# A change to a kernel

A Trainium2 kernel in raw Bass. Each change is traced through the code before it is run; then its result is given, and at the end why.

## The inputs

From the reference program:

~~~python
D_MODEL = 1024
BATCH = 1
SEQ = 256
DEPTH = 1
DEC_BATCH = 1
DEC_SEQ = 1024
PAST_LEN = 128
GRID_W = 64
Q_BLOCK = 128
ROPE_THETA = 10000.0
NORM_EPS = 1e-6
GQA_HEADS = 8
GQA_KV_HEADS = 2
GQA_HEAD_DIM = 64
MLA_HEADS = 8
MLA_Q_RANK = 256
MLA_KV_RANK = 128
MLA_NOPE_DIM = 64
MLA_ROPE_DIM = 32
MLA_V_DIM = 64
GQA_WIDTH = GQA_HEADS * GQA_HEAD_DIM
MLA_WIDTH = MLA_HEADS * MLA_V_DIM
MIX_WIDTH = GQA_WIDTH + MLA_WIDTH
IN_SPLITS = (GQA_WIDTH, GQA_KV_HEADS * GQA_HEAD_DIM, GQA_KV_HEADS * GQA_HEAD_DIM, MLA_Q_RANK, MLA_KV_RANK, MLA_ROPE_DIM)
IN_WIDTH = sum(IN_SPLITS)
D_FF = -(-8 * D_MODEL // (3 * 256)) * 256
kernel_name = 'hymba_gqa_mla_deepnorm_adaln_encoder'
_drawn_inputs = setup_inputs
def setup_inputs(seed: int = 0) -> dict:
    key = jax.random.key(seed)
    ks = jax.random.split(key, 24)
    beta = (8.0 * DEPTH) ** -0.25
    def dense(k, shape, fan_in, mult=1.0):
        return jax.random.normal(k, shape, jnp.float32) * (fan_in ** -0.5) * mult
    def gain(k, n):
        return 1.0 + 0.1 * jax.random.normal(k, (DEPTH, n), jnp.float32)
    def bias(k, n):
        return 0.02 * jax.random.normal(k, (DEPTH, n), jnp.float32)
    return {
        'x_prompt': jax.random.normal(ks[0], (BATCH, SEQ, D_MODEL), jnp.float32),
        'x_sample': jax.random.normal(ks[1], (DEC_BATCH, DEC_SEQ, D_MODEL), jnp.float32),
        'c_prompt': jax.random.normal(ks[2], (BATCH, D_MODEL), jnp.float32),
        'c_sample': jax.random.normal(ks[3], (DEC_BATCH, D_MODEL), jnp.float32),
        'w_ada': dense(ks[4], (DEPTH, D_MODEL, 6 * D_MODEL), D_MODEL, 0.5),
        'b_ada': bias(ks[5], 6 * D_MODEL),
        'w_in': dense(ks[6], (DEPTH, D_MODEL, IN_WIDTH), D_MODEL),
        'gqa_q_norm': gain(ks[7], GQA_HEAD_DIM),
        'gqa_k_norm': gain(ks[8], GQA_HEAD_DIM),
        'mla_q_norm': gain(ks[9], MLA_Q_RANK),
        'w_uq': dense(ks[10], (DEPTH, MLA_Q_RANK, MLA_HEADS * (MLA_NOPE_DIM + MLA_ROPE_DIM)), MLA_Q_RANK),
        'mla_kv_norm': gain(ks[11], MLA_KV_RANK),
        'w_ukv': dense(ks[12], (DEPTH, MLA_KV_RANK, MLA_HEADS * (MLA_NOPE_DIM + MLA_V_DIM)), MLA_KV_RANK),
        'grp_norm_a': gain(ks[13], GQA_WIDTH),
        'grp_norm_b': gain(ks[14], MLA_WIDTH),
        'w_out': dense(ks[15], (DEPTH, MIX_WIDTH, D_MODEL), MIX_WIDTH, beta),
        'ln1_g': gain(ks[16], D_MODEL),
        'ln1_b': bias(ks[17], D_MODEL),
        'w_gate': dense(ks[18], (DEPTH, D_MODEL, D_FF), D_MODEL),
        'w_up': dense(ks[19], (DEPTH, D_MODEL, D_FF), D_MODEL),
        'w_down': dense(ks[20], (DEPTH, D_FF, D_MODEL), D_FF, beta),
        'ln2_g': gain(ks[21], D_MODEL),
        'ln2_b': bias(ks[22], D_MODEL),
    }
def setup_inputs(seed=0):
    import zlib
    import numpy as np
    out = dict(_drawn_inputs(seed))
    spreads = {}
    factors = {'b_ada': 3.548,
     'gqa_q_norm': 8.0,
     'gqa_k_norm': 8.0,
     'mla_q_norm': 8.0,
     'mla_kv_norm': 4.025,
     'grp_norm_a': 5.232,
     'grp_norm_b': 5.749,
     'ln1_b': 2.883,
     'ln2_b': 2.851}
    for name, (base, spread) in spreads.items():
        noise = np.random.default_rng([zlib.crc32(name.encode()), seed]).standard_normal(out[name].shape)
        drawn = base * np.exp(spread * noise) if base else spread * noise
        out[name] = __import__('jax').numpy.asarray(drawn.astype(out[name].dtype))
    for name, factor in factors.items():
        out[name] = (out[name] * factor).astype(out[name].dtype)
    return out
~~~

## The kernel

This version passes the check below. Parts that the changes do not touch are left out, as marked.

~~~python
import concourse.bass as bass
from concourse import mybir
from contextlib import ExitStack
F32 = mybir.dt.float32
F32R = mybir.dt.float32r
ALU = mybir.AluOpType
ACT = mybir.ActivationFunctionType
AX = mybir.AxisListType
P = 128
D = 1024
KT = D // P
S_PROMPT, S_SAMPLE = 256, 1024
TOK = S_PROMPT + S_SAMPLE
NT = TOK // P
NTP = S_PROMPT // P
EPS = 1e-6
HA, KVA, DA = 8, 2, 64
# ... lines 18 to 26 left out
BANKS_H = [(0, 384), (384, 768), (768, W_IN)]
# ... lines 28 to 30 left out
NP = NT // 2
# ... lines 32 to 36 left out
    def __init__(self, eng, sem, start=0):
        self.eng, self.sem, self.n = eng, sem, start
# ... lines 39 to 47 left out
    def sem(self, name):
        found = self.sems.enter_context(self.nc.semaphore(name))
        if self.sems is not self.ctx:
            self.first.append(found)
        return found
# ... lines 53 to 58 left out
def encoder_layer(nc, ins, outs):
    ctx = ExitStack()
    with ctx:
# ... lines 62 to 68 left out
        parts = lambda name, shape: [k.dram(f"{name}_{s}_rows", shape) for s in ("hi", "lo")]
# ... lines 70 to 78 left out
        k.sum_rows = k.dram("x_sums_rows", [P, 4, NP - 1, 512])
# ... lines 80 to 85 left out
        with nc.Block() as block:
            head_slots(k)
            k.sems = first_sems
            with ExitStack() as weights, ExitStack() as early:
                k.wuq = [k.sb(weights, f"w_uq_{s}", [P, RQ // P, HM * DM], F32R) for s in ("hi", "lo")]
                k.wukv = [k.sb(weights, f"w_ukv_{s}", [P, HM * (NOPE + VD)], F32R) for s in ("hi", "lo")]
                k.win = [k.sb(weights, f"w_in_{s}", [P, KT, W_IN], F32R) for s in ("hi", "lo")]
# ... lines 93 to 98 left out
            with ExitStack() as weights:
                k.wo = [k.sb(weights, f"w_out_{s}", [P, KT, D], F32R) for s in ("hi", "lo")]
# ... lines 101 to 113 left out
def head_slots(k):
# ... lines 115 to 121 left out
    k.vs = [nc.alloc_sbuf_tensor_at(f"v_{h}", [P, QK_RING, NT, VD + 2], F32R, offset=k.qk_at + QK_RING * 4 * TOK * 4 + m * V_BYTES)
            for m, h in enumerate(("hi", "lo"))]
# ... lines 124 to 127 left out
def load_first_head(k, eng):
# ... lines 129 to 134 left out
    for jobs, done in ((approx, k.first_in[0]), (exact, k.first_in[1])):
        for dst, src in jobs:
            eng.dma_start(dst.bitcast(F32), src).then_inc(done, 16)
def copy_first_head(k, eng, t, q_hi, q_lo, k_hi, k_lo):
# ... lines 139 to 143 left out
    for jobs, done in ((approx, k.first_in[0]), (exact, k.first_in[1])):
        for dst, src in jobs:
            eng.dma_start(dst.bitcast(F32), src.bitcast(F32)).then_inc(done, 16)
# ... lines 147 to 149 left out
    for dst, src in [(qa[1][0:DA, :], head(q_hi)), (qa[1][DA:P, :], head(q_lo)), (qb[1][0:DA, :], head(q_hi))]:
# ... lines 151 to 171 left out
def modulation(k, stage, block):
# ... lines 173 to 212 left out
    def split_hi(act, m):
        raw, hi = pieces[m][1:3]
        act.wait_ge(raw_in[m % 4], 16 * (m // 4 + 1))
        act.activation(hi, raw, ACT.Copy).then_inc(hi_done, 1)
    def split_lo(dve, m):
        raw, hi, lo = pieces[m][1:4]
        dve.wait_ge(hi_done, m + 1)
        dve.tensor_tensor(lo, raw, hi, ALU.subtract).then_inc(lo_done, 1)
# ... lines 221 to 227 left out
    def _(pool):
# ... lines 229 to 232 left out
        for m, (src, raw, hi, lo) in enumerate(pieces):
# ... lines 234 to 248 left out
def projections(k, stage, block):
# ... lines 250 to 264 left out
    u = [sb(f"u_{s}", [P, 2, KT, P], F32R) for s in ("hi", "lo")]
# ... lines 266 to 274 left out
    lath = [sb(f"latents_t_{s}", [P, 3, P], F32R) for s in ("hi", "lo")]
# ... lines 276 to 282 left out
    va_s = [sb(f"va_{s}", [P, KVA * DA], F32R) for s in ("hi", "lo")]
    vm_s = [sb(f"vm_{s}", [P, HM * VD], F32R) for s in ("hi", "lo")]
# ... lines 285 to 326 left out
    for t, after, part in ((A, 3, LAT), (A, 3, QK), (B, 3, LAT), (B, 3, QK), (A - 1, 4, MLA), (A, 4, MLA), (B, 4, MLA)):
        order += [(t + after, g) for g in part]
    number = {ng: m for m, ng in enumerate(order)}
    def all_stored(eng):
        grouped_stored(eng)
        for done in (out_v, out_qm, out_kn, out_vm):
            eng.wait_ge(done, 32 * NT)
# ... lines 334 to 339 left out
    def all_read(eng):
        eng.wait_ge(t_ready, len(order))
        eng.wait_ge(kv_ready, 2 * NT)
        for done in (vm_lo, qm_roped, qk_ready, lat_ready, lath_ready):
            eng.wait_ge(done, NT)
# ... lines 345 to 352 left out
    def _(sp):
# ... lines 354 to 366 left out
        def store(dst, src, done):
            for d, x in zip(dst, src):
                sp.dma_start(d, x).then_inc(done, 16)
# ... lines 370 to 421 left out
    def _(pe):
# ... lines 423 to 429 left out
        def h_bank(t, b):
            lo, hi = BANKS_H[b]
            if t >= 1:
                pe.wait_ge(h_free, 3 * (t - 1) + b + 1)
            out = bank(k, 2 + b)[:, 0:hi - lo]
            for j in range(KT):
                mm = three(pe, out, [u[0][:, t % 2, j, :], u[1][:, t % 2, j, :]],
                           [w[:, j, lo:hi] for w in k.win], j == 0, j == KT - 1)
            mm.then_inc(h_ready, 1)
        def h_first():
            for j in range(KT):
                pe.wait_ge(k.lo_done, j + 1)
                for b, (lo, hi) in enumerate(BANKS_H):
                    mm = three(pe, bank(k, 2 + b)[:, 0:hi - lo], [u[0][:, 0, j, :], u[1][:, 0, j, :]],
                               [w[:, j, lo:hi] for w in k.win], j == 0, j == KT - 1)
# ... lines 445 to 519 left out
    def _(act):
# ... lines 521 to 526 left out
        def h_copy(t, m):
            lo, hi = BANKS_H[m]
# ... lines 529 to 533 left out
            act.activation(hs[:, t % 2, lo:hi], bank(k, 2 + m)[:, 0:hi - lo], ACT.Copy).then_inc(h_free, 1)
# ... lines 535 to 537 left out
        def mla_hi(t):
            act.wait_ge(t_free, number[t + 4, 7] + 1)
            q, qh, kn, knh = mla_tr(t)
            act.activation(qh, q, ACT.Copy).then_inc(qm_hi, 1)
            act.activation(knh, kn, ACT.Copy).then_inc(kn_hi, 1)
        def vm_high(t):
# ... lines 544 to 546 left out
            act.activation(vm_s[0][:, :], kvs[:, t % 2, 1, :], ACT.Copy).then_inc(vm_hi, 1)
        def va_high(t):
# ... lines 549 to 551 left out
            act.activation(va_s[0][:, :], hs[:, t % 2, C_VA:C_QL], ACT.Copy).then_inc(va_hi, 1)
        def take_latents(t):
# ... lines 554 to 556 left out
            act.activation(latf[:, :, :], src[:, 0:3 * P].rearrange("p (q c) -> p q c", c=P), ACT.Copy).then_inc(t_free, 1)
        def take_grouped(t):
# ... lines 559 to 562 left out
            act.activation(q, src.rearrange("p (q c) -> p q c", c=P), ACT.Copy).then_inc(t_free, 1)
# ... lines 564 to 566 left out
            act.activation(kt[:, 0, :], src[:, 0:P], ACT.Copy).then_inc(uf_ready, 1)
            act.activation(kt[0:ROPE, 1, :], src[0:ROPE, P:2 * P], ACT.Copy).then_inc(t_free, 1)
            act.wait_ge(t_free, number[t + 3, 4] + 1)
            act.activation(qh, q, ACT.Copy).then_inc(q_hi, 1)
            act.activation(kh[:, 0, :], kt[:, 0, :], ACT.Copy).then_inc(uf_ready, 1)
            act.activation(kh[0:ROPE, 1, :], kt[0:ROPE, 1, :], ACT.Copy).then_inc(k_hi, 1)
        def take_q(t):
            for half in range(2):
# ... lines 575 to 577 left out
                act.activation(qms[:, t % 2, half * 4 * DM:(half + 1) * 4 * DM], bank(k, 6 + half)[:, 0:4 * DM], ACT.Copy).then_inc(qm_free, 1)
        def take_mla(t):
# ... lines 580 to 582 left out
            for g in range(2):
                src = take(t + 4, 5 + g)
                act.activation(q_out[:, 4 * g:4 * g + 4, :], src[0:DM, :].rearrange("p (q c) -> p q c", c=P), ACT.Copy).then_inc(t_free, 1)
# ... lines 586 to 588 left out
            act.activation(k_out, src.rearrange("p (q c) -> p q c", c=P), ACT.Copy).then_inc(t_free, 1)
        def take_kv(t):
            for half in range(2):
# ... lines 592 to 594 left out
                act.activation(kvs[:, t % 2, half, :], bank(k, 6 + half)[:, :], ACT.Copy).then_inc(kv_free, 1)
# ... lines 596 to 599 left out
        for n in TURNS:
# ... lines 601 to 620 left out
            if n < NT:
# ... lines 622 to 624 left out
                act.activation(u[0][:, n % 2, :, :], uf[:, :, :], ACT.Copy).then_inc(u_hi, 1)
# ... lines 626 to 686 left out
    def _(pool):
# ... lines 688 to 695 left out
        def va_low(t):
# ... lines 697 to 699 left out
            pool.tensor_tensor(va_s[1][:, :], hs[:, t % 2, C_VA:C_QL], va_s[0][:, :], ALU.subtract).then_inc(va_lo, 1)
        def vm_low(t):
# ... lines 702 to 704 left out
            pool.tensor_tensor(vm_s[1][:, :], kvs[:, t % 2, 1, :], vm_s[0][:, :], ALU.subtract).then_inc(vm_lo, 1)
        def mla_low(t):
            q, qh, kn, knh = mla_tr(t)
            pool.wait_ge(qm_hi, t + 1)
            pool.tensor_tensor(q.bitcast(F32R), q, qh, ALU.subtract).then_inc(qm_lo, 1)
            pool.wait_ge(kn_hi, t + 1)
            pool.tensor_tensor(kn.bitcast(F32R), kn, knh, ALU.subtract).then_inc(kn_lo, 1)
# ... lines 712 to 729 left out
        for dst, src in grouped(B):
# ... lines 731 to 746 left out
        for dst, src in zip(k.vs, k.va):
# ... lines 748 to 750 left out
    def _(dve):
        link = Link(dve, dv)
        def rope(out, x, cos, sin, heads, w, tmp):
            c2 = cos[:, None, None, :].to_broadcast([P, heads, 2, w])
            s1 = sin[:, None, :].to_broadcast([P, heads, w])
            link(dve.tensor_tensor(tmp[:, :, 0:w], x[:, :, w:2 * w], s1, ALU.mult))
            link(dve.tensor_tensor(tmp[:, :, w:2 * w], x[:, :, 0:w], s1, ALU.mult))
            link(dve.tensor_tensor(x.rearrange("p h (a c) -> p h a c", a=2), x.rearrange("p h (a c) -> p h a c", a=2), c2, ALU.mult))
            link(dve.tensor_tensor(out[:, :, 0:w], x[:, :, 0:w], tmp[:, :, 0:w], ALU.subtract))
# ... lines 760 to 777 left out
        def x_hat(t):
# ... lines 779 to 783 left out
            dve.tensor_scalar(xh[:, t % 2, :], xt[:, t % 2, :], mv[:, t % 2, 0:1], std[:, t % 2, :], ALU.subtract, ALU.mult).then_inc(xhat_ready, 1)
# ... lines 785 to 801 left out
        def split_latents(t):
# ... lines 803 to 806 left out
            dve.tensor_tensor(lath[1][:, :, :], latf[:, :, :], lath[0][:, :, :], ALU.subtract).then_inc(lath_ready, 1)
# ... lines 808 to 831 left out
        def low(x, hi):
            return dve.tensor_tensor(x.bitcast(F32R), x, hi, ALU.subtract)
# ... lines 834 to 852 left out
        for n in TURNS:
# ... lines 854 to 865 left out
            if n < NT:
                dve.wait_ge(u_hi, n + 1)
                dve.tensor_tensor(u[1][:, n % 2, :, :], uf[:, :, :], u[0][:, n % 2, :, :], ALU.subtract).then_inc(u_ready, 1)
# ... lines 869 to 895 left out
def attention(k, stage, block):
# ... lines 897 to 909 left out
    ph = [sb(f"p_{s}", [P, PS, 1024], F32R) for s in ("hi", "lo")]
# ... lines 911 to 914 left out
    on = sb("o_head", [P, 2, NT, VD])
# ... lines 916 to 990 left out
        before = m - 3 if m < ITEMS else m - 1
        if before >= 0:
            eng.wait_ge(a_free, before + 1)
    def load(eng, g):
# ... lines 995 to 997 left out
        if gqa(g):
            hi, lo = (x[g * DA:(g + 1) * DA, :] for x in k.qa_t)
            jobs = [(qs[0][s][0:DA, :], hi), (qs[0][s][DA:P, :], lo), (qs[1][s][0:DA, :], hi)]
# ... lines 1001 to 1003 left out
        for dst, src in jobs:
# ... lines 1005 to 1011 left out
        if gqa(g):
            hi, lo = (x[n * DA:(n + 1) * DA, :] for x in k.ka_t)
            jobs = [(ks[0][s][0:DA, :], hi), (ks[0][s][DA:P, :], hi), (ks[1][s][0:DA, :], lo)]
# ... lines 1015 to 1021 left out
        for dst, src in jobs:
# ... lines 1023 to 1025 left out
        for dst, src in zip(vs, values):
            eng.dma_start(dst[:, s, :, 0:VD].bitcast(F32), rows(src)).then_inc(v_in[s], 16)
    @block.sync
    def _(sp):
        for g in range(1, H):
            sp.wait_ge(m_row, g + 1)
            if g == CLEAR_AT:
                for done in k.first:
                    sp.sem_clear(done)
# ... lines 1035 to 1215 left out
    def _(act):
        def exp(g, u):
# ... lines 1218 to 1228 left out
            act.activation(ph[0][:, c % PS, 0:w], pf[:, c % PS, 0:w], ACT.Copy).then_inc(p_hi, 1)
        def take_outputs(g, part):
            act.wait_ge(pv_done, g * UNITS + (1 if part == 0 else UNITS))
            if part == 0:
# ... lines 1233 to 1236 left out
                act.activation(oc[:, g % 2, 0:S_PROMPT], O_PAIR[0:VD + 1, 0, 0:S_PROMPT], ACT.Copy).then_inc(o_free, 1)
            else:
                for m in range(2):
                    act.activation(oc[:, g % 2, S_PROMPT + m * 512:S_PROMPT + (m + 1) * 512], O_PAIR[0:VD + 1, m, :], ACT.Copy).then_inc(o_free, 1)
        def w_out_hi(j):
# ... lines 1242 to 1244 left out
            act.activation(k.wo[0][:, j, :], wo_raw[:, :], ACT.Copy, scale=gain[:, j:j + 1]).then_inc(wo_hi, 1)
# ... lines 1246 to 1268 left out
    def _(dve):
        def p_low(g, u):
# ... lines 1271 to 1273 left out
            dve.tensor_tensor(ph[1][:, c % PS, 0:w], pf[:, c % PS, 0:w], ph[0][:, c % PS, 0:w], ALU.subtract).then_inc(p_lo, 1)
# ... lines 1275 to 1291 left out
        def divide(g, lo, hi):
            tr = A_PAIR[:, lo // 5, lo % 5 * VC:(hi - 1) % 5 * VC + VC].rearrange("p (t c) -> p t c", c=VC)
            link(dve.reciprocal(rec[:, lo:hi, None], tr[:, :, VD:VD + 1]))
            return dve.tensor_tensor(on[:, g % 2, lo:hi, :], tr[:, :, 0:VD], rec[:, lo:hi, None].to_broadcast([P, hi - lo, VD]), ALU.mult)
# ... lines 1296 to 1307 left out
        def w_out_low(j):
            dve.wait_ge(wo_hi, j + 1)
            dve.scalar_tensor_tensor(k.wo[1][:, j, :], wo_raw[:, :], gain[:, j:j + 1], k.wo[0][:, j, :], ALU.mult, ALU.subtract).then_inc(wo_lo, 1)
# ... lines 1311 to 1339 left out
    at = lambda kb, name, shape: k.nc.alloc_sbuf_tensor_at(name, shape, F32, offset=k.qk_at + 1024 * kb)
# ... lines 1341 to 1349 left out
def output(k, block):
    nc = k.nc
    KB = 1024
    at = lambda kb, name, shape, dt=F32: nc.alloc_sbuf_tensor_at(name, shape, dt, offset=k.qk_at + kb)
    uf = [at(0, "u2_f32_even", [P, KT, P]), k.at(142, "u2_f32_odd", [P, KT, P])]
    made = k.at(126, "x_sums", [P, 4, 512])
# ... lines 1356 to 1365 left out
    g1 = at(8 * KB, "gate_1", [P, D])
    ln1 = at(50 * KB, "ln1_gain_bias", [P, 2, D])
    mt, ss, ot, o_in = [mt_hi, mt_lo], k.grp_sums, k.ot, k.o_in
    tabs_in, g1_in, modp = k.sem("oc_tabs_in"), k.sem("oc_gate_in"), k.sem("oc_mod_plus_one")
    x_in = [k.sem(f"oc_x_in{s}") for s in range(2)]
    ss_ready, ss_inverted, on_ready = k.sem("ss_ready"), k.sem("ss_inverted"), k.sem("on_ready")
    mt_tr, mt_hi, mt_lo = k.sem("mt_tr"), k.sem("mt_hi"), k.sem("mt_lo")
    mix_ready, mix_free = k.sem("mix_ready"), k.sem("mix_free")
    var_ready, std_ready = k.sem("oc_var"), k.sem("oc_std")
    row_mean, row_squares = k.sem("oc_row_mean"), k.sem("oc_row_squares")
    x1_ready, x1_out = k.sem("x1_ready"), [k.sem(f"x1_out{s}") for s in range(2)]
    xh_ready, u_tr, uf_ready, u2_hi, u2_ready = (k.sem(n) for n in ("oc_xhat", "oc_u_tr", "oc_uf", "u2_hi_ready", "u2_ready"))
    dv = k.sem("oc_dve_link")
    TURNS = range(NT + 3)
    k.mix_ready, k.mix_free, k.uf_ready, k.u2_ready, k.x1_out = mix_ready, mix_free, uf_ready, u2_ready, x1_out
    k.mix_split, k.x1_ready = mt_lo, x1_ready
    def direct(t, m):
        if t % 2 == 0:
            return k.even[m][:, :, t // 2, :], uf[0][:, :, :].rearrange("p (h j) c -> p h (j c)", h=2)
        return k.odd[m][:, t // 2, :], uf[1][:, 4:8, :].rearrange("p j c -> p (j c)")
    @block.gpsimd
    def _(pool):
        flat = lambda x: x.rearrange("p j c -> p (j c)")
# ... lines 1389 to 1408 stand in the diff
        pool.wait_ge(k.last_sums, 1)
        pool.tensor_tensor(s2, s1, a11, ALU.subtract).then_inc(k.last_sums, 1)
        pool.wait_ge(k.last_sums, 2)
        pool.wait_ge(u2_ready, NT)
        pool.tensor_tensor(s4, a12, s2, ALU.subtract).then_inc(k.last_sums, 1)
        for m in range(2):
            pool.wait_ge(x1_out[m], 16 * (NT // 2))
        pool.tensor_tensor(s3, a11, a21, ALU.subtract).then_inc(k.last_sums, 1)
    @block.sync
    def _(sp):
        def load_o(t):
            sp.dma_start(ot[:, t % 3, :], k.o[t * P:(t + 1) * P, :]).then_inc(o_in[t % 3], 16)
        def load_x(t):
            sp.dma_start(y[:, t % 2, :], xrow(k, t)).then_inc(x_in[t % 2], 16)
        for s, n in enumerate((128, 112)):
            sp.wait_ge(k.o_out[s], n)
        sp.wait_ge(k.o_first, 16)
        for t in range(NTP):
            load_o(t)
        sp.wait_ge(k.s_ready, k.units)
        with nc.allow_non_contiguous_dma(reason="columns of the modulation, once"):
            for s in range(2):
                for m, part in enumerate((4, 3)):
                    sp.dma_start(modt[:, s, m, :], k.mod[s, part * D:(part + 1) * D].rearrange("(j p) -> p j", p=P)).then_inc(tabs_in, 16)
        def load_gate(s):
            sp.dma_start(g1[:, :], k.mod[s, 2 * D:3 * D].partition_broadcast(P)).then_inc(g1_in, 16)
        load_x(0)
        load_gate(0)
        for m, g in enumerate(("ln1_g", "ln1_b")):
            sp.dma_start(ln1[:, m, :], k.i[g][0, :].partition_broadcast(P)).then_inc(tabs_in, 16)
        load_x(1)
        sp.wait_ge(k.o_out[1], 128)
        load_o(2)
        for n in TURNS:
            if n == NTP + 1:
                sp.wait_ge(k.mix_free, NTP)
                load_gate(1)
            if n + 3 < NT:
                sp.wait_ge(mt_tr, 2 * (n + 1))
                load_o(n + 3)
# ... lines 1449 to 1457 stand in the diff
                if t + 2 < NT:
                    sp.wait_ge(x1_out[t % 2], 16 * (t // 2 + 1))
                    sp.wait_ge(xh_ready, t + 1)
                    load_x(t + 2)
            if n == NT - 1:
                sp.wait_ge(mt_tr, 2 * NT)
                for half in range(2):
                    k.load_raw(sp, 0, half)
    @block.tensor
    def _(pe):
        def mix_t(t):
            pe.wait_ge(on_ready, t + 1)
            if t == 0:
                pe.wait_ge(k.e_done, k.units - 1)
            for m in range(2):
                if t >= 1:
                    pe.wait_ge(mt_lo, 2 * (t - 1) + m + 1)
                for q in range(4):
                    j = 4 * m + q
                    mm = pe.transpose(bank(k, m)[:, q * P:(q + 1) * P], ot[:, t % 3, j * P:(j + 1) * P], k.ident[:, :])
                mm.then_inc(mt_tr, 1)
        def mix_half(t, m):
# ... lines 1480 to 1483 left out
        def first_mix():
# ... lines 1485 to 1491 left out
            mix_half(0, 1).then_inc(mix_ready, 1)
# ... lines 1493 to 1502 left out
        def second_mix():
# ... lines 1504 to 1507 left out
            mix_half(1, 1).then_inc(mix_ready, 1)
        first_mix()
        second_mix()
        for n in TURNS[3:]:
# ... lines 1512 to 1519 left out
            if n - 1 < NT:
                mix_half(n - 1, 1).then_inc(mix_ready, 1)
    @block.scalar
    def _(act):
# ... lines 1524 to 1526 left out
        def group_scale(t):
            act.wait_ge(ss_inverted, t + 1)
            for m in range(2):
                ins = act.activation(ot[:, t % 3, m * 512:(m + 1) * 512], ot[:, t % 3, m * 512:(m + 1) * 512], ACT.Copy, scale=ss[:, t % 3, m:m + 1])
            ins.then_inc(on_ready, 1)
        def mix_hi(t):
            for m in range(2):
                act.wait_ge(mt_tr, 2 * t + m + 1)
                if m == 0 and t >= 2:
                    act.wait_ge(mix_ready, t - 1)
                act.activation(mt[0][:, t % 2, 4 * m:4 * m + 4, :], bank(k, m).rearrange("p (q c) -> p q c", c=P), ACT.Copy).then_inc(mt_hi, 1)
        def row_moments(t):
            act.wait_ge(mix_free, t + 1)
            act.activation(row[:, t % 2, 1:2], row[:, t % 2, 0:1], ACT.Copy, scale=-1.0 / D).then_inc(row_mean, 1)
# ... lines 1541 to 1544 left out
        def root(t):
            act.wait_ge(var_ready, t + 1)
            act.activation(std[:, 1, :], mv[:, 1, 1:2], ACT.Sqrt, bias=k.eps[:, 0:1]).then_inc(std_ready, 1)
        def modulate(t):
            act.wait_ge(u_tr, t + 1)
            if t == 0:
                act.wait_ge(modp, 1)
                act.wait_ge(k.o_out[1], 128)
            if t >= 2:
                act.wait_ge(u2_ready, t - 1)
                act.wait_ge(k.sums_made, 4 * (t // 2))
            seq = 0 if t < NTP else 1
            for j in range(KT):
                ins = act.activation(uf[t % 2][:, j, :], k.bank[3][:, j // 4, j % 4 * P:(j % 4 + 1) * P], ACT.Identity,
                                     bias=modt[:, seq, 1, j:j + 1], scale=modt[:, seq, 0, j:j + 1])
            ins.then_inc(uf_ready, 1)
            act.wait_ge(uf_ready, t + 1)
            act.activation(*direct(t, 0), ACT.Copy).then_inc(u2_hi, 1)
        group_root(0)
        group_scale(0)
        k.take_last()
        for n in TURNS:
            if n == NT + 1:
# ... lines 1568 to 1583 stand in the diff
                k.squares(act, t)
                group_root(t)
                if t < 3:
# ... lines 1587 to 1595 stand in the diff
    def _(dve):
        link = Link(dve, dv)
        def group_inverse(t):
            dve.wait_ge(ss_ready, t + 1)
            dve.reciprocal(ss[:, t % 3, :], ss[:, t % 3, :]).then_inc(ss_inverted, 1)
        def mix_lo(t):
            for m in range(2):
                dve.wait_ge(mt_hi, 2 * t + m + 1)
                dve.tensor_tensor(mt[1][:, t % 2, 4 * m:4 * m + 4, :], bank(k, m).rearrange("p (q c) -> p q c", c=P),
                                  mt[0][:, t % 2, 4 * m:4 * m + 4, :], ALU.subtract).then_inc(mt_lo, 1)
        def moments(t):
            for m in range(2):
                link(dve.bn_stats(stats[:, 1, 6 * m:6 * m + 6], y[:, t % 2, m * 512:(m + 1) * 512]))
            dve.bn_aggr(mv[:, 1, :], stats[:, 1, :]).then_inc(var_ready, 1)
        def second_norm(t):
            dve.wait_ge(var_ready, t + 1)
            dve.wait_ge(std_ready, 2 * t + 2)
            link(dve.reciprocal(std[:, 1, :], std[:, 1, :]))
            return dve.tensor_scalar(r[:, :], y[:, t % 2, :], mv[:, 1, 0:1], std[:, 1, :], ALU.subtract, ALU.mult)
        def residual(t):
            dve.wait_ge(mix_ready, t + 1)
            if t in (0, NTP):
                dve.wait_ge(g1_in, 16 if t == 0 else 32)
# ... lines 1619 to 1629 left out
            dve.scalar_tensor_tensor(yt, yt, std[:, 0, :], ln1[:, 1, :], ALU.mult, ALU.add).then_inc(x1_ready, 1)
            dve.wait_ge(x1_ready, t + 1)
            moments(t)
        def u_low(t):
            dve.wait_ge(u2_hi, t + 1)
            (low, src), (high, _) = direct(t, 1), direct(t, 0)
            dve.tensor_tensor(low, src, high, ALU.subtract).then_inc(u2_ready, 1)
        group_inverse(0)
        mix_lo(0)
        k.normalise_last()
        group_inverse(1)
        mix_lo(1)
        group_inverse(2)
        dve.wait_ge(tabs_in, 96)
        for s in range(2):
            ins = dve.tensor_scalar(modt[:, s, 0, :], modt[:, s, 0, :], 1.0, None, ALU.add)
        ins.then_inc(modp, 1)
        for n in TURNS[2:]:
            if 3 <= n < NT - 1:
                group_inverse(n + 1)
            if 0 <= n - 2 < NT:
                residual(n - 2)
            if n == 2:
# ... lines 1653 to 1663 stand in the diff
                u_low(n - 3)
            if 0 <= n - 2 < NT:
                if n >= 3:
                    dve.wait_ge(u_tr, n - 2)
                second_norm(n - 2).then_inc(xh_ready, 1)
def feed_forward_memory(k):
    nc = k.nc
    k.at = lambda kb, name, shape, dt=F32: nc.alloc_sbuf_tensor_at(name, shape, dt, offset=k.wo_at + int(1024 * kb))
    two = lambda kb, step, name, shape: [k.at(kb + step * m, f"{name}_{s}", shape, F32R) for m, s in enumerate(("hi", "lo"))]
    k.even = two(146, 20, "x_even", [P, 2, NP, 512])
    k.odd = two(186, 10, "x_odd", [P, NP, 512])
    k.x_op = {"a11": [x[:, 0, :, :] for x in k.even], "a12": [x[:, 1, :, :] for x in k.even], "a22": [x[:, :, :] for x in k.odd]}
    k.x_sum = {}
    for name, kb in (("s1", 20), ("s2", 0), ("s3", 64), ("s4", 126)):
        k.x_op[name] = [x[:, :, :] for x in two(kb, 10, f"x_{name}", [P, NP, 512])]
        k.x_sum[name] = k.at(kb + 10, f"x_{name}_f32", [P, NP, 512])
    k.w_op = {p: two(kb, 2, f"gate_up_{p}", [P, 4, P]) for p, kb in ((1, 108), (2, 40), (3, 112), (4, 56), (5, 48), (6, 44), (7, 52))}
    k.raw_gu = k.at(100, "gate_up_raw", [P, 2, KT, P])
    k.gu_in_a, k.gu_in_b = k.sem("gu_in_a"), k.sem("gu_in_b")
    k.w_hi, k.w_lo, k.w_made = (k.sem(n) for n in ("gate_up_hi", "gate_up_lo", "gate_up_sums"))
    k.sums_made, k.sums_out = k.sem("x_sums_made"), k.sem("x_sums_out")
    k.last_sums, k.s_hi, k.s_lo = k.sem("x_sums_last"), k.sem("x_sums_hi"), k.sem("x_sums_lo")
    k.sums_in = {name: k.sem(f"x_sums_in_{name}") for name in ("s2", "s1", "s3", "s4")}
    k.gu_prod, k.p1_copied = k.sem("gu_products"), k.sem("p1_copied")
    k.p1 = k.at(84, "product_1", [P, 2, HALF])
    k.w_t = {5: k.at(50, "gate_up_t1", [P, 4, P]), 6: k.at(124, "gate_up_t2", [P, 4, P]), 4: k.at(58, "gate_up_t4", [P, 4, P])}
W_ORDER = (1, 2, 6, 5, 7, 4, 3)
S_ORDER = ((6, 0), (5, 0), (6, 1), (5, 1), (7, 0), (7, 1), (3, 0), (3, 1))
S_NAME = {6: "s2", 5: "s1", 7: "s3", 3: "s4"}
S_MADE = {"s1": 1, "s2": 2, "s4": 3, "s3": 4}
def w_split(f, p):
# ... lines 1695 to 1700 stand in the diff
    for f in range(NF):
        after = ((1, f + 1),) if f + 1 < NF else ()
        ps = ((7, 0), (4, 0), (3, 0)) + after if f == 0 else ((2, f), (6, f), (5, f), (7, f)) + after + ((4, f), (3, f))
        turns += [(p, g, s) for p, g in ps for s in range(2)]
    k.turns, k.number = turns, {turn: m + 1 for m, turn in enumerate(turns)}
    k.through = lambda p, f: max(k.number[p, f, 0], k.number[p, f, 1])
    def cols(s):
        return slice(SUBS[s][0] * P, SUBS[s][1] * P)
    def out_of(p, f, s):
        pair = k.bank[{2: 1, 5: 2, 3: 2}.get(p, 3 * (f % 2))]
        return pair[:, s, 0:(SUBS[s][1] - SUBS[s][0]) * P]
    def w_high(act, p, f):
        if p in (1, 2, 3):
            act.wait_ge(k.gu_in_a if p == 1 else k.gu_in_b, 32 * (f + 1))
        else:
            act.wait_ge(k.w_made, 4 * f + {5: 1, 6: 2, 7: 3, 4: 4}[p])
        if f == 0:
            act.wait_ge(k.mix_ready, NT)
            if p == 3:
# ... lines 1720 to 1750 stand in the diff
        if f >= 2:
            act.wait_ge(k.h_even, 2 * (f - 2) + s + 1)
        else:
            act.wait_ge(k.mix_ready, NT)
        act.activation(k.p1[:, f % 2, cols(s)], out_of(1, f, s), ACT.Copy).then_inc(k.p1_copied, 1)
# ... lines 1756 to 1762 stand in the diff
    def s_low(dve, p, s):
        a, b = SUBS[s]
        name = S_NAME[p]
        dve.wait_ge(k.s_hi, S_ORDER.index((p, s)) + 1)
        if s == 1 and p in (6, 5):
            dve.wait_ge(k.last_sums, S_MADE["s4" if p == 6 else "s2"])
        dve.tensor_tensor(k.x_op[name][1][:, a:b, :], k.x_sum[name][:, a:b, :], k.x_op[name][0][:, a:b, :], ALU.subtract).then_inc(k.s_lo, 1)
    def load_raw(sp, f, half):
# ... lines 1771 to 1779 stand in the diff
    rows_of = {1: "a11", 2: "a12", 3: "s4", 4: "a22", 5: "s1", 6: "s2", 7: "s3"}
    p1 = k.p1
    first = [k.at(89, "hidden_a11", [P, HALF]), k.at(120, "hidden_x", [P, HALF])]
    a12, a21, a22 = (k.at(kb, f"hidden_{n}", [P, HALF]) for kb, n in ((96.5, "a12"), (91.5, "a21"), (60, "a22")))
    sg = k.at(94, "silu_gate", [P, HALF])
    dw = k.at(116, "down_blocks", [P, 4, 256])
    def even_of(f):
        return a12 if f % 2 else first[f // 2 % 2]
    def odd_of(f):
        return a22 if f % 2 else a21
    prod, p1_copied = k.gu_prod, k.p1_copied
    u2_copied, u3_copied = k.sem("u2_copied"), k.sem("u3_copied")
    silu_even, silu_odd = k.sem("silu_even"), k.sem("silu_odd")
    gate_even, up_odd, up_even = k.sem("gate_even"), k.sem("up_odd"), k.sem("up_even")
    h_even, h_odd = k.sem("hidden_even"), k.sem("hidden_odd")
    even_out, odd_out = k.sem("hidden_even_out"), k.sem("hidden_odd_out")
    dw_in, dw_made, dw_out = k.sem("down_blocks_in"), k.sem("down_blocks_made"), k.sem("down_blocks_out")
    h_made, s_out = k.sem("hidden_sums_made"), {n: k.sem(f"hidden_{n}_out") for n in ("s1", "s2", "s3", "s4")}
    k.up_even, k.gate_even, k.silu_odd, k.h_even, k.h_odd = up_even, gate_even, silu_odd, h_even, h_odd
    k.even_out, k.odd_out, k.s_out, k.dw_out = even_out, odd_out, s_out, dw_out
    @block.sync
    def _(sp):
        def load_blocks(f):
            i, r = f // 2, f % 2
            if f >= 1:
                sp.wait_ge(dw_out, 16 * f)
            for m in range(2):
                sp.dma_start(dw[:, 2 * m:2 * m + 2, :], rows(k.i["w_down"][0])[:, 2 * i + m, :].rearrange("p (c h x) -> p c h x", c=2, h=2)[:, :, r, :]).then_inc(dw_in, 16)
        def store_odd(f):
            sp.wait_ge(h_odd, 2 * f + 2)
            sp.dma_start(k.hidden[f, :, 1, :], odd_of(f)[:, :]).then_inc(odd_out, 16)
        def store_even(f):
            sp.wait_ge(h_even, 2 * f + 2)
            sp.dma_start(k.hidden[f, :, 0, :], even_of(f)[:, :]).then_inc(even_out, 16)
        sp.wait_ge(k.x1_out[0], 16 * (NT // 2))
        sp.wait_ge(k.x1_out[1], 16 * (NT // 2))
# ... lines 1816 to 1821 stand in the diff
        for f in range(NF - 1):
            sp.wait_ge(k.w_lo, w_split(f, 3))
            k.load_raw(sp, f + 1, 1)
            load_blocks(f)
            store_odd(f)
            if f + 2 < NF:
                sp.wait_ge(k.w_lo, w_split(f + 1, 7))
                k.load_raw(sp, f + 2, 0)
            store_even(f)
        load_blocks(NF - 1)
        k.first_steps(sp)
        store_odd(NF - 1)
        store_even(NF - 1)
    @block.gpsimd
    def _(pool):
        def block_sums(f):
            pool.wait_ge(dw_in, 32 * (f + 1))
            b11, b12, b21, b22 = (dw[:, m, :] for m in range(4))
            pool.tensor_tensor(b11, b12, b11, ALU.subtract).then_inc(dw_made, 1)
            pool.tensor_tensor(b12, b22, b12, ALU.subtract).then_inc(dw_made, 1)
            pool.wait_ge(dw_made, 4 * f + 2)
            pool.tensor_tensor(b22, b22, b11, ALU.subtract).then_inc(dw_made, 1)
            pool.wait_ge(dw_made, 4 * f + 3)
            pool.tensor_tensor(b21, b21, b22, ALU.subtract).then_inc(dw_made, 1)
            pool.wait_ge(dw_made, 4 * f + 4)
            pool.dma_start(k.down_sums[f // 2].rearrange("p m (h x) -> p m h x", h=2)[:, :, f % 2, :], dw[:, :, :]).then_inc(dw_out, 16)
        def third_sum(i):
# ... lines 1849 to 1851 left out
            if i >= 1:
                pool.wait_ge(s_out["s2"], 16 * i)
            else:
                pool.wait_ge(k.x1_ready, NT)
            pool.tensor_tensor(x[:, :], a11[:, :], a21[:, :], ALU.subtract).then_inc(h_made, 1)
            pool.wait_ge(h_made, 4 * i + 1)
            pool.dma_start(k.hidden_sums[i, :, 2, :], x[:, :]).then_inc(s_out["s3"], 16)
        def other_sums(i):
# ... lines 1860 to 1864 left out
            pool.dma_start(k.hidden_sums[i, :, 0, :], x[:, :]).then_inc(s_out["s1"], 16)
            pool.wait_ge(even_out, 16 * (2 * i + 1))
            pool.tensor_tensor(a11[:, :], x[:, :], a11[:, :], ALU.subtract).then_inc(h_made, 1)
            pool.wait_ge(h_made, 4 * i + 3)
            pool.dma_start(k.hidden_sums[i, :, 1, :], a11[:, :]).then_inc(s_out["s2"], 16)
            pool.wait_ge(h_even, 4 * i + 4)
            pool.wait_ge(odd_out, 16 * (2 * i + 1))
            pool.tensor_tensor(a21[:, :], a12[:, :], a11[:, :], ALU.subtract).then_inc(h_made, 1)
            pool.wait_ge(h_made, 4 * i + 4)
            pool.dma_start(k.hidden_sums[i, :, 3, :], a21[:, :]).then_inc(s_out["s4"], 16)
        for f in range(NF):
            if f % 2:
                third_sum(f // 2)
            if f + 1 < NF:
                k.w_sums(pool, f + 1)
# ... lines 1880 to 1883 left out
    def _(pe):
        def unit(p, f, s):
            a, b = SUBS[s]
            pe.wait_ge(k.w_lo, w_split(f, p))
# ... lines 1888 to 1900 left out
                if f == 0:
                    pe.wait_ge(k.mix_free, NT - 1)
                else:
                    pe.wait_ge(gate_even, 2 * (f - 1) + s + 1)
            if p == 5:
                if f == 0:
                    pe.wait_ge(k.mix_free, NT)
                else:
                    pe.wait_ge(up_even, 2 * (f - 1) + s + 1)
            if p == 6:
                pe.wait_ge(p1_copied, 2 * f + s + 1)
            if p == 7:
                pe.wait_ge(u2_copied, 2 * f + s + 1)
            if p == 4:
                pe.wait_ge(u3_copied, 2 * f + s + 1)
            if p == 3:
                pe.wait_ge(up_odd, 2 * f + s + 1)
            for j in range(4):
                mm = three(pe, out_of(p, f, s), [x[:, j, :] for x in w_op[p]],
                           [x[:, a:b, j * P:(j + 1) * P] for x in x_op[rows_of[p]]], j == 0 and p in (1, 2, 5), j == 3, p in (6, 7, 4, 3))
            mm.then_inc(prod, 1)
        for turn in k.turns:
# ... lines 1923 to 1929 stand in the diff
        def copy_u2(f, s):
            act.wait_ge(prod, number[6, f, s])
            if f % 2 and f >= 2:
                act.wait_ge(even_out, 16 * (f - 1))
                act.wait_ge(h_made, 4 * (f // 2))
            if f % 2 == 0 and f >= 2:
                act.wait_ge(s_out["s1"], 16 * (f // 2))
                act.wait_ge(h_made, 4 * (f // 2) - 1)
            if f == 0:
                act.wait_ge(k.mix_ready, NT)
            if f == 1:
                act.wait_ge(k.x1_ready, NT)
            act.activation(even_of(f)[:, cols(s)], out_of(6, f, s), ACT.Copy).then_inc(u2_copied, 1)
        def copy_u3(f, s):
            act.wait_ge(prod, number[7, f, s])
            if f % 2 and f >= 2:
                act.wait_ge(odd_out, 16 * (f - 1))
                act.wait_ge(h_made, 4 * (f // 2) - 2)
            if f % 2 == 0 and f >= 2:
                act.wait_ge(s_out["s4"], 16 * (f // 2))
            act.activation(odd_of(f)[:, cols(s)], out_of(7, f, s), ACT.Copy).then_inc(u3_copied, 1)
        def silu_first(f, s):
# ... lines 1952 to 1963 left out
        k.w_high(act, 7, 0)
        k.s_high(act, 7, 0)
        k.s_high(act, 7, 1)
        for f in range(NF):
            more = f + 1 < NF
            k.w_high(act, 4, f)
            k.w_high(act, 3, f)
# ... lines 1971 to 1978 left out
            if f == 0:
                for s in range(2):
                    copy_u3(f, s)
                k.w_high(act, 1, 1)
                k.w_high(act, 2, 1)
            else:
                if more:
                    k.w_high(act, 1, f + 1)
                    k.w_high(act, 2, f + 1)
# ... lines 1988 to 1992 left out
            if more:
                k.w_high(act, 6, f + 1)
                for s in range(2):
                    k.copy_p1(act, f + 1, s)
                k.w_high(act, 5, f + 1)
                k.w_high(act, 7, f + 1)
# ... lines 1999 to 2004 left out
    def _(dve):
# ... lines 2006 to 2031 left out
        k.w_low(dve, 7, 0)
        k.s_low(dve, 7, 0)
        k.s_low(dve, 7, 1)
        for f in range(NF):
            more = f + 1 < NF
            k.w_low(dve, 4, f)
            k.w_low(dve, 3, f)
# ... lines 2039 to 2046 left out
            if more:
                k.w_low(dve, 1, f + 1)
                k.w_low(dve, 2, f + 1)
# ... lines 2050 to 2057 left out
            if more:
                k.w_low(dve, 6, f + 1)
                k.w_low(dve, 5, f + 1)
                k.w_low(dve, 7, f + 1)
# ... lines 2062 to 2071 left out
D_ORDER = (1, 6, 7, 4, 5, 3, 2)
# ... lines 2073 to 2077 left out
    at = k.at
# ... lines 2079 to 2086 left out
def down_parts(k):
# ... lines 2088 to 2092 left out
    def step_done(eng, n):
        p, i = STEPS[n]
        done = D_ORDER.index(p)
        if i == NI - 1:
            eng.wait_ge(k.d_prod, NP * (done + 1))
        else:
            eng.wait_ge(k.step_done, (NI - 1) * done + i + 1)
    def load_step(sp, n):
        p, i = STEPS[n]
        m = n % RING
        if n < RING:
            sp.wait_ge(k.gu_prod, k.through(FREED[n], NF - 1))
# ... lines 2105 to 2118 left out
    def step_high(act, n):
        m = n % RING
        act.wait_ge(k.step_in[m], 32 * (n // RING + 1))
        act.activation(k.h_op[m][0][:, :], k.h_raw[m][:, :], ACT.Copy)
        act.activation(k.d_op[m][0][:, :], k.d_raw[m][:, :], ACT.Copy).then_inc(k.step_hi, 1)
    def step_low(dve, n):
        m = n % RING
        dve.wait_ge(k.step_hi, n + 1)
        dve.tensor_tensor(k.h_op[m][1][:, :], k.h_raw[m][:, :], k.h_op[m][0][:, :], ALU.subtract)
        dve.tensor_tensor(k.d_op[m][1][:, :], k.d_raw[m][:, :], k.d_op[m][0][:, :], ALU.subtract).then_inc(k.step_lo, 1)
# ... lines 2129 to 2139 left out
def down(k, block):
    at, sumf, h_op, d_op = k.at, k.sumf, k.h_op, k.d_op
    prod, lo = k.d_prod, k.step_lo
# ... lines 2143 to 2163 left out
    def made(eng, p, q):
# ... lines 2165 to 2201 left out
    def _(pe):
# ... lines 2203 to 2224 left out
        def unit(n, q):
            p, i = STEPS[n]
            pe.wait_ge(lo, n + 1)
# ... lines 2228 to 2244 left out
    def _(act):
        def copy(p, q):
            made(act, p, q)
# ... lines 2248 to 2254 left out
            act.activation(half_of(t, c), product_of(p, q), ACT.Copy).then_inc(by_scalar, 1)
# ... lines 2256 to 2270 left out
    def _(dve):
        def take(p, q):
            made(dve, p, q)
# ... lines 2274 to 2299 left out
        def centre(t, nth):
# ... lines 2301 to 2303 left out
            dve.scalar_tensor_tensor(sumf[:, t, :], sumf[:, t, :], mv[:, t, 0:1], ln2[:, 0, :], ALU.subtract, ALU.mult).then_inc(centred, 1)
# ... lines 2305 to 2373 left out
~~~

## The check

Each version is built for the chip and then run in the instruction-level simulator with its race detector on. The run must end, and the outputs must be finite and agree with the reference within bounds. A version can fail by a data race, a semaphore race, a deadlock, NaN or inf, wrong values, a read of memory that it has not written, or a refusal by the build. The simulator fills memory that was never written with NaN and refuses most reads of bytes that still belong to an earlier tile.

## Change 1, to the kernel above

~~~diff
--- before.py
+++ after.py
@@ -1389,20 +1389,23 @@
         a11, a12, a21, a22 = (flat(x) for x in (uf[0][:, 0:4, :], uf[0][:, 4:8, :], uf[1][:, 0:4, :], uf[1][:, 4:8, :]))
         s1, s2, s4, s3 = (made[:, m, :] for m in range(4))
         for q in range(NP - 1):
+            if q == NP - 2:
+                k.w_low(pool, 1, 0)
+                k.w_first_sums(pool)
             pool.wait_ge(uf_ready, 2 * q + 2)
             if q >= 1:
                 pool.wait_ge(k.sums_out, 16 * q)
             pool.tensor_tensor(s1, a21, a22, ALU.add).then_inc(k.sums_made, 1)
             pool.wait_ge(k.sums_made, 4 * q + 1)
             pool.tensor_tensor(s2, s1, a11, ALU.subtract).then_inc(k.sums_made, 1)
+            if q == NP - 2:
+                k.w_low(pool, 2, 0)
             pool.tensor_tensor(s3, a11, a21, ALU.subtract).then_inc(k.sums_made, 1)
             pool.wait_ge(k.sums_made, 4 * q + 2)
             pool.tensor_tensor(s4, a12, s2, ALU.subtract).then_inc(k.sums_made, 1)
             pool.wait_ge(k.sums_made, 4 * q + 4)
             pool.dma_start(k.sum_rows[:, :, q, :], made[:, :, :]).then_inc(k.sums_out, 16)
-        k.w_low(pool, 1, 0)
-        k.w_sums(pool, 0)
-        k.w_low(pool, 2, 0)
+        k.w_other_sums(pool)
         s1, s2, s3, s4 = (k.x_sum[f"s{m}"][:, NP - 1, :] for m in (1, 2, 3, 4))
         pool.wait_ge(uf_ready, NT)
         pool.tensor_tensor(s1, a21, a22, ALU.add).then_inc(k.last_sums, 1)
@@ -1449,9 +1452,12 @@
             t = n - 2
             if n == NT + 1:
                 sp.wait_ge(mix_ready, NT)
+                sp.wait_ge(k.sums_out, 16 * (NP - 2))
+                k.load_sums(sp, "s2", 0, NP - 2)
+                k.load_sums(sp, "s1", 0, NP - 2)
                 sp.wait_ge(k.sums_out, 16 * (NP - 1))
-                k.load_sums(sp, "s2")
-                k.load_sums(sp, "s1")
+                k.load_sums(sp, "s2", NP - 2, NP - 1)
+                k.load_sums(sp, "s1", NP - 2, NP - 1)
             if 0 <= t < NT:
                 sp.wait_ge(x1_ready, t + 1)
                 sp.dma_start(k.x1[t * P:(t + 1) * P, :], y[:, t % 2, :]).then_inc(x1_out[t % 2], 16)
@@ -1568,16 +1574,19 @@
                 act.wait_ge(mix_ready, NT)
                 act.wait_ge(k.gu_in_b, 32)
                 act.activation(k.w_op[2][0][:, :, :], k.raw_gu[:, 0, 4:8, :], ACT.Copy).then_inc(k.w_hi, 1)
+                k.w_high(act, 6, 0)
+                k.w_high(act, 5, 0)
             if n == NT + 2:
                 k.copy_p1(act, 0, 0)
-                k.w_high(act, 6, 0)
-                k.w_high(act, 5, 0)
                 k.s_high(act, 6, 0)
                 k.s_high(act, 5, 0)
             if n < NT:
                 mix_hi(n)
             if 0 <= n - 2 < NT:
                 row_moments(n - 2)
+            if n == NT:
+                act.wait_ge(k.gu_in_a, 32)
+                act.activation(k.w_op[1][0][:, :, :], k.raw_gu[:, 0, 0:4, :], ACT.Copy).then_inc(k.w_hi, 1)
             if 0 <= n - 3 < NT:
                 modulate(n - 3)
             for t in {0: [1], 1: [2, 3]}.get(n, [n + 2] if n + 2 < NT else []):
@@ -1587,9 +1596,6 @@
                     group_scale(t)
             if 3 <= n + 1 < NT:
                 group_scale(n + 1)
-            if n == NT:
-                act.wait_ge(k.gu_in_a, 32)
-                act.activation(k.w_op[1][0][:, :, :], k.raw_gu[:, 0, 0:4, :], ACT.Copy).then_inc(k.w_hi, 1)
             if 0 <= n - 2 < NT:
                 root(n - 2)
     @block.vector
@@ -1653,11 +1659,12 @@
                 group_inverse(3)
             if n < NT:
                 mix_lo(n)
+            if n == NT + 1:
+                k.w_low(dve, 6, 0)
+                k.w_low(dve, 5, 0)
             if 0 <= n - 2 < NT:
                 first_norm(n - 2)
             if n == NT + 2:
-                k.w_low(dve, 6, 0)
-                k.w_low(dve, 5, 0)
                 k.s_low(dve, 6, 0)
                 k.s_low(dve, 5, 0)
             if 0 <= n - 3 < NT:
@@ -1695,6 +1702,7 @@
     return 7 * f + W_ORDER.index(p) + 1
 def gate_up_parts(k):
     w_op, raw, w_t = k.w_op, k.raw_gu, k.w_t
+    w_t5_first = k.at(138, "gate_up_t1_first", [P, 4, P])
     b11, b12, b21, b22 = raw[:, 0, 0:4, :], raw[:, 1, 0:4, :], raw[:, 0, 4:8, :], raw[:, 1, 4:8, :]
     k.w_source = source = {1: b11, 2: b21, 3: b22, 4: w_t[4][:, :, :], 5: w_t[5][:, :, :], 6: w_t[6][:, :, :], 7: b12}
     turns = [(1, 0, 0), (2, 0, 0), (1, 0, 1), (2, 0, 1), (6, 0, 0), (5, 0, 0), (6, 0, 1), (5, 0, 1)]
@@ -1720,31 +1728,41 @@
                 act.wait_ge(k.x1_ready, NT)
         else:
             act.wait_ge(k.gu_prod, k.through(p, f - 1))
-        act.activation(w_op[p][0][:, :, :], source[p], ACT.Copy).then_inc(k.w_hi, 1)
+        src = w_t5_first[:, :, :] if (p, f) == (5, 0) else source[p]
+        act.activation(w_op[p][0][:, :, :], src, ACT.Copy).then_inc(k.w_hi, 1)
     def w_low(eng, p, f):
         eng.wait_ge(k.w_hi, w_split(f, p))
         if f == 0 and p != 1:
             eng.wait_ge(k.w_lo, w_split(f, p) - 1)
         if p == 5:
             eng.wait_ge(k.w_made, 4 * f + 2)
-        eng.tensor_tensor(w_op[p][1][:, :, :], source[p], w_op[p][0][:, :, :], ALU.subtract).then_inc(k.w_lo, 1)
+        src = w_t5_first[:, :, :] if (p, f) == (5, 0) else source[p]
+        eng.tensor_tensor(w_op[p][1][:, :, :], src, w_op[p][0][:, :, :], ALU.subtract).then_inc(k.w_lo, 1)
+    def w_first_sums(pool):
+        made = k.w_made
+        pool.wait_ge(k.gu_in_a, 32)
+        pool.tensor_tensor(w_t5_first[:, :, :], b12, b11, ALU.subtract).then_inc(made, 1)
+        pool.wait_ge(made, 1)
+        pool.wait_ge(k.gu_in_b, 32)
+        pool.tensor_tensor(w_t[6][:, :, :], b22, w_t5_first[:, :, :], ALU.subtract).then_inc(made, 1)
+    def w_other_sums(pool):
+        made = k.w_made
+        pool.tensor_tensor(b12, b22, b12, ALU.subtract).then_inc(made, 1)
+        pool.wait_ge(made, 2)
+        pool.wait_ge(k.mix_ready, NT)
+        pool.tensor_tensor(w_t[4][:, :, :], b21, w_t[6][:, :, :], ALU.subtract).then_inc(made, 1)
     def w_sums(pool, f):
         made = k.w_made
         pool.wait_ge(k.gu_in_a, 32 * (f + 1))
-        if f == 0:
-            pool.wait_ge(k.mix_ready, NT)
-        else:
-            pool.wait_ge(k.gu_prod, k.through(5, f - 1))
+        pool.wait_ge(k.gu_prod, k.through(5, f - 1))
         pool.tensor_tensor(w_t[5][:, :, :], b12, b11, ALU.subtract).then_inc(made, 1)
         pool.wait_ge(made, 4 * f + 1)
         pool.wait_ge(k.gu_in_b, 32 * (f + 1))
-        if f >= 1:
-            pool.wait_ge(k.w_lo, w_split(f - 1, 6))
+        pool.wait_ge(k.w_lo, w_split(f - 1, 6))
         pool.tensor_tensor(w_t[6][:, :, :], b22, w_t[5][:, :, :], ALU.subtract).then_inc(made, 1)
         pool.tensor_tensor(b12, b22, b12, ALU.subtract).then_inc(made, 1)
         pool.wait_ge(made, 4 * f + 2)
-        if f >= 1:
-            pool.wait_ge(k.gu_prod, k.through(4, f - 1))
+        pool.wait_ge(k.gu_prod, k.through(4, f - 1))
         pool.tensor_tensor(w_t[4][:, :, :], b21, w_t[6][:, :, :], ALU.subtract).then_inc(made, 1)
     def copy_p1(act, f, s):
         act.wait_ge(k.gu_prod, k.number[1, f, s])
@@ -1756,7 +1774,7 @@
     def s_high(act, p, s):
         a, b = SUBS[s]
         name = S_NAME[p]
-        act.wait_ge(k.sums_in[name], 16)
+        act.wait_ge(k.sums_in[name], 32 if s == 1 and p in (6, 5) else 16)
         if s == 1 or p == 7:
             act.wait_ge(k.last_sums, S_MADE[name])
         act.activation(k.x_op[name][0][:, a:b, :], k.x_sum[name][:, a:b, :], ACT.Copy).then_inc(k.s_hi, 1)
@@ -1771,9 +1789,10 @@
         js = slice(4 * half, 4 * half + 4)
         for m, name in enumerate(("w_gate", "w_up")):
             sp.dma_start(raw[:, m, js, :], rows(k.i[name][0])[:, js, f * P:(f + 1) * P]).then_inc(k.gu_in_b if half else k.gu_in_a, 16)
-    def load_sums(sp, name):
-        sp.dma_start(k.x_sum[name][:, 0:NP - 1, :], k.sum_rows[:, S_MADE[name] - 1, :, :]).then_inc(k.sums_in[name], 16)
+    def load_sums(sp, name, lo=0, hi=NP - 1):
+        sp.dma_start(k.x_sum[name][:, lo:hi, :], k.sum_rows[:, S_MADE[name] - 1, lo:hi, :]).then_inc(k.sums_in[name], 16)
     k.cols, k.out_of, k.w_high, k.w_low, k.w_sums, k.copy_p1 = cols, out_of, w_high, w_low, w_sums, copy_p1
+    k.w_first_sums, k.w_other_sums = w_first_sums, w_other_sums
     k.s_high, k.s_low, k.load_sums, k.load_raw = s_high, s_low, load_sums, load_raw
 def gate_up(k, block):
     x_op, w_op, raw, number, through, cols, out_of = k.x_op, k.w_op, k.raw_gu, k.number, k.through, k.cols, k.out_of
@@ -1816,6 +1835,7 @@
         sp.wait_ge(k.uf_ready, NT)
         k.load_sums(sp, "s3")
         sp.wait_ge(k.last_sums, 4)
+        sp.wait_ge(k.w_lo, w_split(0, 5))
         k.load_sums(sp, "s4")
         sp.wait_ge(k.w_lo, w_split(0, 7))
         k.load_raw(sp, 1, 0)
@@ -1923,7 +1943,7 @@
             unit(*turn)
             if turn == (1, 0, 0):
                 k.late_u_t[0]()
-            if turn == (2, 0, 0):
+            if turn == (1, 0, 1):
                 k.late_u_t[1]()
     @block.scalar
     def _(act):
~~~

### Trace

1. Hunks in order.
 - Pool loop: at q = NP-2 = 3, `k.w_low(pool, 1, 0)` and `k.w_first_sums(pool)` come before the waits, and `k.w_low(pool, 2, 0)` comes after s2. `k.w_other_sums` follows the loop.
 - SP, n = 11: the s2 and s1 loads are split into rows 0:3 and 3:4.
 - ACT: splits 6 and 5 move from n = 12 to n = 11. Split 1 moves ahead of `modulate` at n = 10.
 - DVE: `w_low` of 6 and 5 moves from n = 12 to n = 11.
 - Parts: new tile `w_t5_first` at KiB 138. `w_sums` loses its f = 0 branches. The `s_high` wait becomes 32 for s = 1 of p 6 and 5. `load_sums` takes a row range.
 - Gate-up SP: an extra wait on `w_lo` before the s4 load.
 - PE: `late_u_t[1]` follows turn (1,0,1), where it followed (2,0,0).

2. Sizes: [P,4,P] in F32 is 2048 bytes, so `w_t5_first` fills KiB 138-140. `x_sums` is 126-134 and `u2_f32_odd` is 142-146, so the tile lies between them. `x_sum["s4"]` is 136-146, and its load of rows 0:4 fills 136-144, over the new tile. Readers of the new tile are Pool (w_t[6]), ACT (w_high 5) and DVE (w_low 5). The added `sp.wait_ge(k.w_lo, w_split(0, 5))` is w_lo >= 4. `w_low(dve, 5, 0)` waits for w_hi 4 and w_made 2, so that value comes after all three readers. Row 4 of s4 starts at 144, clear of the tile. Whether a tile in lines 1356-1365 uses 134-142 is left out.

3. Does the write of w_t[6] (KiB 124-126) still have its order? The removed f = 0 wait was `k.mix_ready, NT`. It also protected w_t[5] at 50-52, inside w_out (0-64), which the new tile avoids. w_t[4] at 58 is in w_out too, and `w_other_sums` keeps `pool.wait_ge(k.mix_ready, NT)` before it. The printed `k.at` tiles leave 124-126 clear of `x_sums` (from 126). Other users are unprinted.

4. The same mix_ready wait stood before the last sums, whose s1 and s2 go to KiB 38-40 and 18-20, in w_out. `w_other_sums` runs before them and holds that wait.

5. Who writes each source before its read? b11 and b12 come with gu_in_a = 32, and b22 with gu_in_b = 32; `w_first_sums` waits for both at the right places. t5 is awaited by `pool.wait_ge(made, 1)` before t6 reads it. `w_other_sums` overwrites b12, whose only earlier reader, t5, is done. w_made still runs 1 (t5), 2 (t6), 3 (b12), 4 (t4), as `{5: 1, 6: 2, 7: 3, 4: 4}` needs. w_low of 5 formerly worked in place (w_t[5] at 50 is w_op[5] low). It now has a separate source, and ACT reads the same one under `(p, f) == (5, 0)`.

6. w_hi order: p1 at n = 10, p2, 6 and 5 at n = 11, giving 1, 2, 3, 4, which matches W_ORDER. w_lo: Pool adds 1 and 2, DVE adds 3 and 4, each behind `w_split - 1`. No counts cross.

7. Is there a deadlock around q = 3? Pool needs w_hi 1. ACT gives it at n = 10 before modulate(7), after gu_in_a.
 - SP loads raw at n = 9 behind mt_tr 20, x1_ready 8 and xh_ready 8, all of which come from turns up to 9. modulate(6) needs sums_made 12, that is q = 0 to 2 only.
 - Pool then waits for uf_ready 8 (modulate(7), n = 10), makes s1 and s2, and waits for w_hi 2. ACT gives that at the start of n = 11, after mix_ready 10.
 - ACT's w_high(6) needs w_made 2, made before s1. modulate(8) needs sums_made 16, after Pool's w_low(2), which needs only w_hi 2 and w_lo 1 from Pool itself.
 - DVE at n = 11 waits for w_lo 2 (Pool) and w_hi 4 (ACT, before modulate(8)). No link returns to DVE's later n = 11 work. The chain runs forward.

8. The early p1 split writes KiB 108-110, and Pool's low part 110-112. The raw halves (100-108) are loaded behind `sp.wait_ge(mt_tr, 2 * NT)`, and gu_in_a carries that order to ACT and Pool. The splits of 6 and 5 write 44-52 in w_out, and w_high holds `act.wait_ge(k.mix_ready, NT)` for f = 0.

9. PE: late_u_t[1] (evidently tile 9) now follows (1,0,1), which reads a11, even tiles only. The last is tile 8, u2_ready 9. u_low(8) on DVE precedes second_norm(9), so unit (1,0,1) can run before tile 9 is transposed. At n = 12 ACT's copy_p1 and s_high(6,0), (5,0) need no tile 9 either. Does the unit wait for u2_ready NT for s = 1? That would lock up, but lines 1888-1900 are left out and nothing printed says so.

10. SP split: sums_out >= 48 means q = 0 to 2 are stored, since q = 3's DMA is issued after `pool.wait_ge(k.sums_out, 48)`. Rows 0:3 and row 3 of the DRAM tensor are disjoint, so q = 3's store does not touch the first load. sums_out 64 then covers row 3. Waiting for it at n = 11 before the tile 9 store is harmless, because Pool's q = 3 needs nothing from that store.

11. `s_high` for s = 0 waits for 16 on a semaphore that receives two DMAs, 0:3 and 3:4. Can the second help meet 16 while the first is in flight? The Trainium skill on DMA says two DMAs in flight on one semaphore can pass a prefix wait early, and completion is not FIFO per issuing engine. SP does not wait for the first load before issuing the second; between them stands only sums_out 64. On silicon this is a real hazard. Both DMAs come from the one SP queue. Between them come the s1 load and the sums_out wait, which is long only if SP reaches it early. The printed kernel has prefix waits on SP stores too: Pool's `even_out, 16 * (2 * i + 1)`, on a semaphore that store_even(1) raises as well. That does not make it safe, but it bears on what the check flags. The suspicion stays open.

12. Data range of that read: s = 0 must lie in rows 0:3. SUBS is not printed. A bank holds 512 columns, four rows, so (0,4) is possible in principle, but 2+3 or 3+2 fits HALF = 640. s = 1 waits for 32 and for last_sums. The in-place s_low of rows 0:b does not meet row 3's load under such a split.

13. Other counts: w_sums is now called only for f >= 1, so `through(5, f - 1)` and `w_split(f - 1, 6)` are always valid. s3 and s4 use the default range, one DMA each, with 16 right. Pool operands are all in SBUF.

14. Ranking: no certain fault follows from the printed lines. The riskiest new access is the s = 0 read of x_sum on 16 (semaphore race, step 11), then the unseen occupants of 124-126 and 138-140. The boldest new tile, `w_t5_first`, is closed against the s4 load by `sp.wait_ge(k.w_lo, w_split(0, 5))`. The forecast is a pass, with a semaphore race as the main alternative.

Verdict before the run: it passes the check (chance of passing: 66 in 100).

### Result

The version failed with a semaphore race.

~~~text
SemaphoreRace: SP (I-8585) increments semaphore 226:x_sums_in_s2 from 16 to 32 and is not ordered after Activation (I-9649)'s wait for it >= 16, which can be met by SP (I-8582) (incremented it to 16) and also by this update: on hardware the wait may pass after either.
~~~

## Trying a fix

Step 11: I-8582 and I-8585 are likely SP's s2 loads of rows 0:3 and 3:4, I-9649 ACT's 16-wait in s_high(6,0). SP must see sums_in at 16 before each second load; s1 has the same slip. Raising ACT's wait to 32 would undo the split.

~~~diff
--- before.py
+++ after.py
@@ -1457,5 +1457,7 @@
                 k.load_sums(sp, "s1", 0, NP - 2)
                 sp.wait_ge(k.sums_out, 16 * (NP - 1))
+                sp.wait_ge(k.sums_in["s2"], 16)
                 k.load_sums(sp, "s2", NP - 2, NP - 1)
+                sp.wait_ge(k.sums_in["s1"], 16)
                 k.load_sums(sp, "s1", NP - 2, NP - 1)
             if 0 <= t < NT:
~~~

Each second load is now issued after the first has raised its semaphore to 16, so its increment comes after the one that ACT counts, and 16 can only mean rows 0:3. The new SP waits depend only on loads already issued, so they close no cycle, and no memory is added. What remains is a fault the race hid, such as an unprinted tile at 138-140 or the late transposes; that weighs less than the cure. Chance of passing: 80 in 100.

The patched version passed the check.

The pass confirms that the two added SP waits order each row 3 load's increment after the one that `s_high` counts for s = 0; the patched version was not run on a chip. The patch cures the fault and keeps the split, but gives up any overlap of the two loads of a name. "SP must see" is too strong: a separate semaphore for row 3 would also do. The `s1` wait was not tested alone.

## Why change 1 failed

An increment that a wait for at least a count did not count is safe when it comes after the wait, or after the increments counted; the second load's came after neither. The Trainium skill on DMA says that engines finish independently, so two loads in flight can reach 16 together, and a chip can read stale rows. Before the change each name had one load, the only source of its 16.

The trace in hindsight. Step 11 found the pair: "`s_high` for s = 0 waits for 16 on a semaphore that receives two DMAs". It also named the rule that makes this a hazard, then left it open, and step 14 forecast a pass. It let `even_out, 16 * (2 * i + 1)` bear on what the check flags. Other waits near that one are unprinted, so the comparison proved nothing about the new pair.

The printed lines settled it, so step 14's "no certain fault follows from the printed lines" was false. Between the two s2 loads SP has only the s1 load and `sp.wait_ge(k.sums_out, 16 * (NP - 1))`, which Pool's DMA raises and which depends on nothing of `sums_in`. No ACT progress past `s_high` feeds it.

Step 10's counts of 48 and 64 hold, but they order the DRAM rows, not the completion semaphore. The tiles at KiB 124-126 and 138-140, the second worry of step 14, stay where they are in the patched version, which passed.

To carry over. When one DMA is split into two on the same semaphore and a consumer waits for the first part's count, look for a line that makes the second DMA's issue follow that wait or the first's completion; if none exists, the count can be met by a mix of both.
